# Two conditioned layers: long convolution, neighbourhood and differential attention, gated feed-forward

A Trainium2 kernel in raw Bass, and a series of changes to it. Each change is traced through the code, then its result is given.

Each of `DEPTH = 2` layers runs on five engine queues that are ordered by hand-written semaphores and drains. The sync queue loads 48 modulation strips into three `ada` slots and the weight strips into two `wraw` slots; GpSimd splits each weight strip into `whi` and `wlo`, and the Tensor engine multiplies them three ways into PSUM. The layer then runs a spectral long convolution, a neighbourhood attention, a differential attention with queries `daq` and keys `dak`, a gated merge through `macc`, and a feed-forward block through `gact`. The Scalar engine copies, exponentiates and rounds, and the Vector engine multiplies, reduces and subtracts. SBUF buffers made by `at` share bytes between phases, so each reuse must be ordered by a wait or a drain.

## The inputs

The reference program's inputs, by name, type and shape:

~~~text
x_prompt: float32 [1, 128, 1024]
x_sample: float32 [1, 512, 1024]
cache_na_k: float32 [1, 2, 128, 8, 64]
cache_na_v: float32 [1, 2, 128, 8, 64]
cache_da_k: float32 [1, 2, 128, 8, 64]
cache_da_v: float32 [1, 2, 128, 8, 64]
c: float32 [1, 1024]
c_ctx: float32 [1024]
w_ada: float32 [2, 1024, 6144]
b_ada: float32 [2, 6144]
norm_mix: float32 [2, 1024]
norm_ffn: float32 [2, 1024]
w_in: float32 [2, 1024, 7680]
hy_conv_w: float32 [2, 3, 1536]
hy_conv_b: float32 [2, 1536]
hy_filt_w1: float32 [2, 33, 64]
hy_filt_b1: float32 [2, 64]
hy_filt_w2: float32 [2, 64, 64]
hy_filt_b2: float32 [2, 64]
hy_filt_w3: float32 [2, 64, 2048]
hy_filt_freq: float32 [2, 64]
hy_bias: float32 [2, 2, 512]
na_rpb: float32 [2, 8, 15, 31]
da_lambda: float32 [2, 4, 32]
da_subln: float32 [2, 64]
w_lift: float32 [2, 3, 512, 1024]
w_out: float32 [2, 1024, 1024]
w_ffn_in: float32 [2, 1024, 5632]
w_ffn_out: float32 [2, 2816, 1024]
norm_final: float32 [1024]
~~~

## The kernel

This version passes the check below. Parts that the changes do not touch are left out, as marked.

~~~python
import math
from contextlib import ExitStack
import numpy as np
import concourse.bass as bass
from concourse import mybir
F32 = mybir.dt.float32
F32R = mybir.dt.float32r
BF16 = mybir.dt.bfloat16
ALU = mybir.AluOpType
ACT = mybir.ActivationFunctionType
AX = mybir.AxisListType.X
DEPTH = 2
D = 1024
KD = D // 128
C = 128
L = 512
T = C + L
HALF = T // 2
NT = T // 128
BW = 512
KB = BW // 128
HEADS = 8
GW = 64
ROWS = L // GW
BLK = 16
DFF = 2816
KF = DFF // 128
KFH = KF // 2
FEAT = 33
HID = 64
EPS = 1e-6
NEG = -1e30
DA_SCALE = 32 ** -0.5
TW = T + 2
LAT0 = C + 1
N_UHY, N_NA, N_DA, N_MERGE, N_OUT = 12, 12, 12, 36, 8
N_FIN, N_FOUT = 2 * KFH, KFH
S_UHY = 0
S_NA = S_UHY + N_UHY
S_DA = S_NA + N_NA
S_MERGE = S_DA + N_DA
S_OUT = S_MERGE + N_MERGE
S_FFN = S_OUT + N_OUT
STRIPS = S_FFN + 2 * (N_FIN + N_FOUT)
N_ADA = 6 * KD
ADA_SLOTS = 3
NA_BLOCKS = [[0, 1], [0, 1, 2], [1, 2, 3], [2, 3]]
NA_BIAS0 = [2, 1, 1, 0]
MASK0 = [0, 2, 5, 8]
P_BADA, P_NMIX, P_NFFN, P_CW, P_CB, P_HB, P_END = 0, 48, 56, 64, 100, 112, 120
R_SUB, R_LAM, R_LI, R_END = 0, 64, 192, 194
W_LA, W_LB, W_CA, W_CB, W_EPS, W_M0, W_END = 0, 1, 2, 3, 4, 5, 7
def build(nc, a):
    ctx = ExitStack()
    with ctx:
        def sem(name):
            return ctx.enter_context(nc.semaphore(name))
        top = [-(-nc.sbuf_base // 32) * 32]
        def keep(name, shape, dt):
            size = int(np.prod(shape[1:])) * (2 if dt == BF16 else 4)
            t = nc.alloc_sbuf_tensor_at(name, list(shape), dt, offset=top[0])
            top[0] += -(-size // 32) * 32
            return t
# ... lines 64 to 91 left out
        def at(name, kib, shape, dt=F32):
            size = int(np.prod(shape[1:])) * (2 if dt == BF16 else 4)
            off = base + int(round(kib * 1024))
            assert off % 4 == 0 and off + size <= nc.sbuf_usable_end, (name, off + size)
            return nc.alloc_sbuf_tensor_at(name, list(shape), dt, offset=off)
# ... lines 97 to 142 left out
        NRPB = 7 * 31 + 48
        rpbr = at("rpbr", 131.5, [128, HEADS, NRPB])
        nap = [at(f"nap{i}", 140 + 2 * i, [128, 512]) for i in range(2)]
        napt = [at(f"napt{i}", 144 + 2 * i, [128, 4, 128]) for i in range(2)]
        nkout = at("nkout", 148, [128, BW])
        daq = at("daq", 71, [128, KB, T])
        dak = at("dak", 81, [128, KB, T])
        yda_hi = at("yda_hi", 71, [128, KB, T], F32R)
        yda_lo = at("yda_lo", 81, [128, KB, T], F32R)
        dav = at("dav", 91, [128, NT, BW])
        dao = at("dao", 111.5, [128, NT, BW])
        dckt = at("dckt", 121.5, [128, BW])
        dcv = at("dcv", 123.5, [128, BW])
        dckz = at("dckz", 125.5, [128, 2, KB, 128])
        dkz = at("dkz", 129.5, [128, 2, KB, 128])
        dp1 = [at(f"dp1{i}", 133.5 + 5 * i, [128, 640]) for i in range(2)]
        dp2 = [at(f"dp2{i}", 136 + 5 * i, [128, 640]) for i in range(2)]
        dpt = [at(f"dpt{i}", 143.5 + 2.5 * i, [128, 5, 128]) for i in range(2)]
        dsw = at("dsw", 143.5, [128, L])
        draw = [at(f"draw{i}", 133.5 + 2.5 * i, [128, T]) for i in range(2)]
        dkout = at("dkout", 148.5, [128, BW])
        dosq = at("dosq", 125.5, [128, NT, BW])
        mghi = at("mghi", 111.5, [128, KD, T], F32R)
        mglo = at("mglo", 131.5, [128, KD, T], F32R)
        sig = [at(f"sig{i}", 91 + 2.5 * i, [128, T]) for i in range(2)]
        macc = [at(f"macc{i}", 96 + 2.5 * i, [128, T]) for i in range(2)]
        ahi = at("ahi", 57.5, [128, KFH, T], F32R)
        alo = at("alo", 86, [128, KFH, T], F32R)
        silu = [at(f"silu{i}", 114.5 + 2.5 * i, [128, T]) for i in range(2)]
        gact = [at(f"gact{i}", 119.5 + 2.5 * i, [128, T]) for i in range(2)]
        xo = at("xo", 57.5, [128, KD, T])
        yo = at("yo", 77.5, [128, NT, D])
        PS = ctx.enter_context(nc.psum_tensor("PS", [128, 8, 512], F32))
        PSF = PS[:, :, :].rearrange("p b n -> p (b n)")
        spectra = nc.dram_tensor("spectra", [2, NT, 128, 3, BW], F32, kind="Internal").ap()
        def pair(p):
            return PS[:, 2 * p:2 * p + 2, 0:HALF]
        def halves(ap):
            return ap.rearrange("p (h n) -> p h n", h=2)
        s_const = sem("consts_in")
        w_in = [sem(f"strip_in{i}") for i in range(2)]
        w_split = sem("strip_split")
        w_used = sem("strip_used")
        s_ada_turn = sem("ada_starts")
        s_turn = sem("split_starts")
        ada_in = [sem(f"ada_in{i}") for i in range(ADA_SLOTS)]
        ada_used = sem("ada_used")
        s_xT = sem("x_turned")
        s_xev = sem("x_kept")
        s_csig = sem("cond_sigmoid")
        s_cs = sem("cond_silu")
        s_merged_free = sem("merged_free")
        s_cleared = sem("layer_sems_cleared")
        s_out = sem("outputs_out")
# ... lines 197 to 248 left out
        s_yna = sem("yna_done")
        s_dq = sem("da_qk_sum")
        s_dqe = sem("da_qk_raw")
        s_drope = sem("da_rope")
        s_dv = sem("da_v_sum")
        s_dve = sem("da_v_kept")
        s_dcache = sem("da_cache_in")
        s_dct = sem("da_turned")
        s_dce = sem("da_turn_kept")
        s_dkz = sem("da_own_keys")
        s_lamv = sem("lambda_dots")
        s_lame = sem("lambda_exp")
        s_ds = sem("da_scores")
        s_dm = sem("da_max")
        s_dp = sem("da_probs")
        s_da = sem("da_diff")
        s_dt = sem("da_diff_turned")
        s_dpt = sem("da_pt_ready")
        s_dpv = sem("da_pv")
# ... lines 268 to 295 left out
        def end_layer(eng, lay, clears=False):
            eng.drain().then_inc(s_layer_end, 1)
            if clears:
                eng.wait_ge(s_layer_end, 3)
                eng.sem_clear(layer_sems)
                eng.sem_inc(s_cleared, 1)
            eng.wait_ge(s_cleared, lay + 1)
        block = ctx.enter_context(nc.Block())
        def grid(ap):
            return ap.rearrange("p (r b c) -> p b r c", r=ROWS, b=4)
        def rows_of(ap):
            return ap.rearrange("p (r c) -> p r c", c=BLK)
        def blocks_of(ap):
            return ap.rearrange("p (b r c) -> p b r c", b=4, c=BLK)
        @block.sync
        def _(sp):
            for dst, src in ((xin[:, :, :], a["x_in"]), (ident[:, :], a["ident"]), (cin[:, :, :], a["cond"]),
                             (identb[:, :], a["identb"]), (ones[:, :], a["ones"]), (maskb[:, :, :], a["maskb"]),
                             (ropec[:, :], a["ropec"]), (ropes[:, :], a["ropes"]), (wcol[:, :], a["wcol"]),
                             (nfin[:, :], a["nfin"])):
                sp.dma_start(dst, src).then_inc(s_const, 16)
            with sp.Fori(0, DEPTH) as lay:
                with sp.Fori(0, N_ADA // ADA_SLOTS) as i:
                    for j in range(ADA_SLOTS):
                        n = lay * N_ADA + i * ADA_SLOTS + j
                        sp.wait_ge(s_merged_free, lay)
                        sp.sem_inc(s_ada_turn, 1)
                        sp.wait_ge(ada_used, n + 1)
                        sp.dma_start(ada[j][:, :, :].rearrange("p k n -> p (k n)"),
                                     a["w_ada"][n]).then_inc(ada_in[j], 16)
                with sp.Fori(0, STRIPS // 2) as i:
                    for j in range(2):
                        n = lay * STRIPS + i * 2 + j
                        sp.wait_ge(w_split, n + 1)
                        sp.dma_start(wraw[j][:, :, :].rearrange("p k n -> p (k n)"),
                                     a["w_strips"][n]).then_inc(w_in[j], 16)
        @block.gpsimd
        def _(pool):
            pool.sem_inc(w_split, 2)
            with pool.Fori(0, DEPTH * STRIPS // 2) as i:
                for j in range(2):
                    pool.wait_ge(w_in[j], 16 * (i + 1))
                    pool.wait_ge(w_used, 2 * i + j + 1)
                    pool.sem_inc(s_turn, 1)
                    raw, hi, lo = (w[j][:, :, :].rearrange("p k n -> p (k n)") for w in (wraw, whi, wlo))
                    nc.gpsimd.tensor_scalar(hi, raw, 1.0, None, ALU.mult)
                    pool.drain()
                    nc.gpsimd.tensor_tensor(lo, raw, hi, ALU.subtract).then_inc(w_split, 1)
        @block.tensor
        def _(pe):
            pe.sem_inc(w_used, 2)
            pe.sem_inc(ada_used, ADA_SLOTS)
            def tiles_of(lay, idx, slot, work):
                pe.wait_ge(w_split, lay * STRIPS + idx + 3)
                for t, (kt, hi, lo, p, start, stop, done) in enumerate(work):
                    out = pair(p)
                    for m, (w, mv) in enumerate(((whi, hi), (whi, lo), (wlo, hi))):
                        for h in range(2):
                            ins = pe.matmul(out[:, h, :], w[slot][:, kt, :], mv[:, h * HALF:(h + 1) * HALF],
                                            start=start and m == 0, stop=stop and m == 2)
                    if done is not None:
                        ins.then_inc(done, 1)
                pe.drain().then_inc(w_used, 1) if done is not None else ins.then_inc(w_used, 1)
            def h_work(p, done, n=KD):
                return [(k, hhi[:, k, :], hlo[:, k, :], p, k == 0, k == KD - 1,
                         done if k == KD - 1 else None) for k in range(KD)]
            def v_strips(lay, idx0, done, free):
                pe.wait_ge(*free)
# ... lines 364 to 377 left out
            def norm_sums(waits):
                for k in range(KD):
                    pe.wait_ge(s_sq, waits + k + 1)
                    for h in range(2):
                        ins = pe.matmul(PS[:, h, 0:HALF], ones[:, :], sq[k % 2][:, h * HALF:(h + 1) * HALF],
                                        start=(k == 0), stop=(k == KD - 1))
                    ins.then_inc(s_ss, 1)
# ... lines 385 to 395 left out
            with pe.Fori(0, DEPTH) as lay:
# ... lines 397 to 399 left out
                def ada_strips(n):
                    for _ in range(n):
                        m = ada_n[0]
                        if m == N_ADA:
                            return
                        ada_n[0] += 1
                        j = m % ADA_SLOTS
                        pe.wait_ge(ada_in[j], 16 * (lay * (N_ADA // ADA_SLOTS) + m // ADA_SLOTS + 1))
                        for k in range(KD):
                            ins = pe.matmul(PS[:, 7, 2 * m:2 * m + 2], ada[j][:, k, :], cs[:, k, :],
                                            start=(k == 0), stop=(k == KD - 1))
                        ins.then_inc(ada_used, 1)
# ... lines 412 to 424 left out
                for n in range(4 * NT):
# ... lines 426 to 428 left out
                    pe.matmul(PS[:, n % 4, :], farg[:, i * 128:(i + 1) * 128], fw3[:, q, :],
                              start=True, stop=True).then_inc(s_hmm, 1)
                    if n % 2:
                        ada_strips(1)
# ... lines 433 to 535 left out
                def na_scores(n):
# ... lines 537 to 542 left out
                    if qb == 0:
                        pe.matmul(out[:, 0:128], q, nak[r0:r0 + 64, ch, 0:C],
                                  start=True, stop=True).then_inc(s_ns, 1)
                        return
                    j = qb - 1
# ... lines 548 to 553 left out
                    pe.matmul(out[:, cache0:cache0 + 128], q, nckT[r0:r0 + 64, ch, :],
                              start=True, stop=True).then_inc(s_ns, 1)
                def na_turn(n):
                    qb = n // HEADS
                    nk = 1 if qb == 0 else len(NA_BLOCKS[qb - 1]) + 1
                    pe.wait_ge(s_np, n + 1)
                    if n >= 2:
                        pe.wait_ge(s_npt, n - 1)
                    for i in range(nk):
                        ins = pe.transpose(PS[:, 2 + n % 2, i * 128:(i + 1) * 128],
                                           nap[n % 2][:, i * 128:(i + 1) * 128], ident[:, :])
                    ins.then_inc(s_nt, 1)
# ... lines 566 to 603 left out
                for c in range(KB):
                    ins = pe.transpose(PS[:, 6, c * 128:(c + 1) * 128], dckt[:, c * 128:(c + 1) * 128], ident[:, :])
                ins.then_inc(s_dct, 1)
                pe.wait_ge(s_drope, 8)
                for c in range(KB):
                    ins = pe.transpose(PS[:, 7, c * 128:(c + 1) * 128], dak[:, c, 0:C], ident[:, :])
                ins.then_inc(s_dct, 1)
                pe.wait_ge(s_dve, 5)
                pe.wait_ge(s_dce, 2)
                pe.wait_ge(s_dkz, 1)
                def da_scores(n):
                    qb, h = n // HEADS, n % HEADS
                    if n >= 2:
                        pe.wait_ge(s_dp, n - 1)
                        pe.wait_ge(s_dpt, n - 1)
                    b = 3 * (n % 2)
                    for m in range(2):
                        f0 = h * 64 + m * 32
                        r0, ch = f0 % 128, f0 // 128
                        q = daq[r0:r0 + 32, ch, qb * 128:(qb + 1) * 128]
                        r1 = r0 - 32 * m
                        own = (dkz if qb == 0 else dckz)[r1:r1 + 64, m, ch, :]
                        if qb:
                            pe.matmul(PS[:, b + 2 * m, :], q, dak[r0:r0 + 32, ch, C:T], start=True, stop=True)
                        ins = pe.matmul(PS[:, b + 1, 384 * m:384 * m + 128],
                                        daq[r1:r1 + 64, ch, qb * 128:(qb + 1) * 128], own, start=True, stop=True)
                    ins.then_inc(s_ds, 1)
                def da_turn(n):
                    qb = n // HEADS
                    pe.wait_ge(s_da, n + 1)
                    if n >= 1:
                        pe.wait_ge(s_dpt, n)
                    if qb:
                        for i in range(4):
                            pe.transpose(PS[:, 6, i * 128:(i + 1) * 128], dp1[n % 2][:, i * 128:(i + 1) * 128],
                                         ident[:, :])
                    pe.transpose(PS[:, 3 * (n % 2) + 1, 128:256], dp1[n % 2][:, 512:640],
                                 ident[:, :]).then_inc(s_dt, 1)
                def da_pv(n):
                    qb, h = n // HEADS, n % HEADS
                    pe.wait_ge(s_dpt, n + 1)
                    if h == 0 and qb >= 1:
                        pe.wait_ge(s_do, qb)
                    hc = slice(h * 64, (h + 1) * 64)
                    vs = [(4, dav[:, 0, hc])] if qb == 0 else \
                        [(i, dav[:, 1 + i, hc]) for i in range(4)] + [(4, dcv[:, hc])]
                    for r, (i, v) in enumerate(vs):
                        ins = pe.matmul(PS[:, 7, hc], dpt[n % 2][:, i, :], v, start=(r == 0), stop=(r == len(vs) - 1))
                    ins.then_inc(s_dpv, 1)
# ... lines 653 to 699 left out
                    def ffn_in(i, j, slot):
                        pe.wait_ge(s_gact, f * KFH + i * 2 + j + 1)
                        for u in range(2):
                            tiles_of(lay, s0 + (i * 2 + j) * 2 + u, (slot + u) % 2,
                                     h_work(2 * j + u, s_fi if u else None))
# ... lines 705 to 732 left out
        def _(act):
            A = nc.scalar.activation
            def norm_squares(waits, xwait):
                for k in range(KD):
                    if xwait is not None:
                        act.wait_ge(xwait[0], xwait[1] + k + 1)
                    if k >= 2:
                        act.wait_ge(s_ss, waits + k - 1)
                    A(sq[k % 2][:, :], x[:, k, :], ACT.Square).then_inc(s_sq, 1)
            def norm_root(waits):
                act.wait_ge(s_ss, waits + KD)
                A(halves(rstd[:, :]), PS[:, 0:2, 0:HALF], ACT.Sqrt, bias=wcol[:, W_EPS:W_EPS + 1],
                  scale=1.0 / D).then_inc(s_rt, 1)
            def norm_apply(waits, which):
                shift = 24 * which
                for k in range(KD):
                    act.wait_ge(s_t, waits + k + 1)
                    if k >= 2:
                        act.wait_ge(s_h, waits + k - 1)
                    for sgm, cols in enumerate((slice(0, C), slice(C, T))):
                        A(hf[k % 2][:, cols], tn[k % 2][:, cols], ACT.Identity,
                          bias=mod[:, shift + k, sgm:sgm + 1], scale=amod[:, which, k, sgm:sgm + 1])
                    act.drain()
                    A(hhi[:, k, :], hf[k % 2][:, :], ACT.Copy).then_inc(s_hi, 1)
            act.wait_ge(s_const, 160)
            A(csig[:, :, :], cin[:, :, :], ACT.Sigmoid).then_inc(s_csig, 1)
            act.wait_ge(s_xev, 2 * NT)
            with act.Fori(0, DEPTH) as lay:
# ... lines 761 to 797 left out
                                s_spout[buf % 2], 16)
                act.wait_ge(s_l1, 1)
                norm_squares(0, None)
                norm_root(0)
                act.wait_ge(s_modr, 1)
                norm_apply(0, 0)
                for b in range(2):
                    act.wait_ge(s_spout[b], 16 * 5)
                for b in range(2):
                    for col in (0, LAT0, LAT0 + 1 + L):
                        nc.scalar.activation(rawu[b][:, col:col + 1], ones[:, 0:1], ACT.Copy, scale=0.0)
                act.wait_ge(s_h, 8)
                for n in range(12):
                    act.wait_ge(s_u, n + 1)
                    if n >= 2:
                        act.wait_ge(s_uconv, n - 1)
                    r = rawu[n % 2]
                    g = grid(r[:, LAT0 + 1:LAT0 + 1 + L])
                    p0, p1 = PS[:, 2 * (n % 4), :], PS[:, 2 * (n % 4) + 1, :]
                    A(r[:, 1:1 + C], p0[:, 0:C], ACT.Copy)
                    A(g[:, 0], rows_of(p0[:, C:C + 128]), ACT.Copy)
                    A(g[:, 1, 0:4], rows_of(p0[:, C + 128:HALF]), ACT.Copy)
                    A(g[:, 1, 4:8], rows_of(p1[:, 0:64]), ACT.Copy)
                    A(g[:, 2:4], p1[:, 64:HALF].rearrange("p (b r c) -> p b r c", b=2, c=BLK),
                      ACT.Copy).then_inc(s_uraw, 1)
                for o in range(2):
                    def load_spectrum(s):
                        fc = FC_ORDER[s]
                        parts = 3 if fc < 2 else 2
                        u = 5 * o + s
                        if u >= 2:
                            act.wait_ge(s_y, u - 1)
                        act.dma_start(hld[u % 2][:, 0:parts, :], spectra[o, fc, :, 0:parts, :]).then_inc(
                            s_hld[u % 2], 16)
                    load_spectrum(0)
                    load_spectrum(1)
                    for i in range(NT):
                        act.wait_ge(s_ztm, 5 * o + i + 1)
                        A(zt[:, i, :], PS[:, i % 4, :], ACT.Copy).then_inc(s_zt, 1)
                    for s in range(2, NT):
                        load_spectrum(s)
                    for c in range(KB):
# ... lines 840 to 843 left out
                        A(ztmp[c % 2][:, 0:T + 1], uhy[:, c, 0:T + 1], ACT.Copy,
                          scale=par[:, P_HB + 4 * o + c:P_HB + 4 * o + c + 1]).then_inc(s_zb, 1)
                        if o == 1:
                            act.wait_ge(s_zn, 4 * o + c + 1)
                            if c == 0:
                                act.wait_ge(s_z, 10)
                            A(yhy_hi[:, c, 0:C], ztmp[c % 2][:, 0:C], ACT.Copy)
                            A(blocks_of(yhy_hi[:, c, C:T]), grid(ztmp[c % 2][:, LAT0:LAT0 + L]), ACT.Copy).then_inc(s_yhi, 1)
                act.wait_ge(s_yhy, 4)
                act.dma_start(nckt[:, :], a["cache_na_k"][lay]).then_inc(s_ncache, 16)
                act.dma_start(ncv[:, :], a["cache_na_v"][lay]).then_inc(s_ncache, 16)
                act.dma_start(rpbr[:, :, :], a["rpb"][lay]).then_inc(s_ncache, 16)
                for n in range(8):
                    act.wait_ge(s_nq, n + 1)
                    dst, sc = (naq, 0.125) if n < 4 else (nak, 1.0)
                    A(halves(dst[:, n % 4, :]), pair(n % 4), ACT.Copy, scale=sc).then_inc(s_nqe, 1)
                act.wait_ge(s_nv, 1)
                for i in range(NT):
                    A(nav[:, i, :], PS[:, i, :], ACT.Copy).then_inc(s_nve, 1)
                act.wait_ge(s_nve, 1)
                act.dma_start(a["new_na_v"][lay], nav[:, 0, :]).then_inc(s_ko, 16)
                act.wait_ge(s_nct, 1)
                A(nckT[:, :, :].rearrange("p c n -> p (c n)"), PS[:, 6, :], ACT.Copy).then_inc(s_nce, 1)
                act.wait_ge(s_nct, 2)
                A(nkout[:, :], PS[:, 7, :], ACT.Copy).then_inc(s_nce, 1)
                act.wait_ge(s_nce, 2)
                act.dma_start(a["new_na_k"][lay], nkout[:, :]).then_inc(s_ko, 16)
# ... lines 871 to 879 left out
                for qb in range(NT):
                    act.wait_ge(s_noT, qb + 1)
                    src = PS[:, 6 + qb % 2, :]
                    A(yna_hi[:, :, qb * 128:(qb + 1) * 128], src.rearrange("p (c n) -> p c n", c=KB),
                      ACT.Copy).then_inc(s_nyhi, 1)
                act.wait_ge(s_yna, 5)
                act.wait_ge(s_ko, 16 * 2)
# ... lines 887 to 890 left out
                for n in range(8):
                    act.wait_ge(s_dq, n + 1)
                    if n >= 2:
                        act.wait_ge(s_drope, n - 1)
                    A(halves(draw[n % 2][:, :]), pair(n % 4), ACT.Copy).then_inc(s_dqe, 1)
                act.wait_ge(s_dv, 1)
                for i in range(NT):
                    A(dav[:, i, :], PS[:, i, :], ACT.Copy).then_inc(s_dve, 1)
                act.wait_ge(s_dve, 1)
                act.dma_start(a["new_da_v"][lay], dav[:, 0, :]).then_inc(s_ko, 16)
                act.wait_ge(s_dct, 1)
                for m in range(2):
                    ins = A(dckz[:, m].rearrange("p c n -> p (c n)"), PS[:, 6, :], ACT.Copy,
                            scale=wcol[:, W_M0 + m:W_M0 + m + 1])
                ins.then_inc(s_dce, 1)
                act.wait_ge(s_dct, 2)
                A(dkout[:, :], PS[:, 7, :], ACT.Copy).then_inc(s_dce, 1)
                act.wait_ge(s_dce, 2)
                act.dma_start(a["new_da_k"][lay], dkout[:, :]).then_inc(s_ko, 16)
                def da_exp(n):
                    qb, b = n // HEADS, 3 * (n % 2)
                    act.wait_ge(s_dm, n + 1)
                    if n >= 2:
                        act.wait_ge(s_dt, n - 1)
# ... lines 915 to 917 left out
                    q = 2 * (n % 2)
                    A(dp1[n % 2][:, lo1:640], s1, ACT.Exp, bias=nmx[:, q:q + 1], scale=DA_SCALE,
                      accum_out=sums[:, 0, n:n + 1])
                    A(dp2[n % 2][:, 0:hi2], s2, ACT.Exp, bias=nmx[:, q + 1:q + 2], scale=DA_SCALE,
                      accum_out=sums[:, 1, n:n + 1]).then_inc(s_dp, 1)
                def da_keep(n):
                    qb = n // HEADS
                    act.wait_ge(s_dt, n + 1)
                    if n >= 2:
                        act.wait_ge(s_dpv, n - 1)
                    if qb:
                        A(dpt[n % 2][:, 0:4, :].rearrange("p i n -> p (i n)"), PS[:, 6, :], ACT.Copy)
                    A(dpt[n % 2][:, 4, :], PS[:, 3 * (n % 2) + 1, 128:256], ACT.Copy).then_inc(s_dpt, 1)
                for n in range(40):
                    da_exp(n)
# ... lines 933 to 936 left out
                A(ssq[:, :], ssq[:, :], ACT.Sqrt, bias=wcol[:, W_EPS:W_EPS + 1],
                  scale=1.0 / 64).then_inc(s_dsr, 1)
                for qb in range(NT):
                    act.wait_ge(s_doT, qb + 1)
                    A(yda_hi[:, :, qb * 128:(qb + 1) * 128], PS[:, qb % 2, :].rearrange("p (c n) -> p c n", c=KB),
                      ACT.Copy).then_inc(s_dyhi, 1)
                act.wait_ge(s_ko, 16 * 4)
                with act.Fori(0, 4) as i:
# ... lines 945 to 950 left out
                    for m in range(2):
                        act.wait_ge(s_macc, i * 2 + m + 1)
                        A(mghi[:, 2 * i + m, :], macc[m][:, :], ACT.Copy).then_inc(s_mhi, 1)
                norm_squares(8, (s_x, 0))
                norm_root(8)
                norm_apply(8, 1)
                for f in range(2):
                    if f:
                        act.wait_ge(s_xf, 8)
                    def ffn_act(i, j):
                        c = f * KFH + i * 2 + j
                        act.wait_ge(s_fi, c + 1)
                        act.wait_ge(s_gact, c + 1)
                        A(halves(silu[j][:, :]), pair(2 * j), ACT.Silu).then_inc(s_silu, 1)
                        act.wait_ge(s_gact, c + 3)
                        A(ahi[:, i * 2 + j, :], gact[j][:, :], ACT.Copy).then_inc(s_ahi, 1)
                    with act.Fori(0, KFH // 2) as i:
                        for j in range(2):
# ... lines 969 to 974 left out
        def _(dve):
            V = nc.vector
# ... lines 977 to 980 left out
                def low(k):
                    dve.wait_ge(s_hi, waits + k + 1)
                    V.tensor_tensor(hlo[:, k, :], hf[k % 2][:, :], hhi[:, k, :], ALU.subtract).then_inc(s_h, 1)
# ... lines 984 to 997 left out
            with dve.Fori(0, DEPTH) as lay:
# ... lines 999 to 1021 left out
                def even_odd(o):
                    for i in range(NT):
                        V.tensor_tensor(heo[:, i, 0, :], hfull[:, i, 2 * o, :], hfull[:, i, 2 * o + 1, :], ALU.add)
                        ins = V.tensor_tensor(heo[:, i, 1, :], hfull[:, i, 2 * o, :], hfull[:, i, 2 * o + 1, :],
                                              ALU.subtract)
                    ins.then_inc(s_heo, 1)
# ... lines 1028 to 1057 left out
                    V.scalar_tensor_tensor(u, r[:, 0:T + 1], par[:, P_CW + n:P_CW + n + 1], u, ALU.mult, ALU.add)
                    dve.drain()
                    V.scalar_tensor_tensor(u, r[:, 2:T + 3], par[:, P_CW + 24 + n:P_CW + 25 + n], u,
                                           ALU.mult, ALU.add).then_inc(s_uconv, 1)
                for o in range(2):
                    for s, fc in enumerate(FC_ORDER):
                        u = 5 * o + s
                        dve.wait_ge(s_z, u + 1)
                        dve.wait_ge(s_hld[u % 2], 16 * (u // 2 + 1))
                        dve.drain()
                        zr, zs = PS[:, 2 * (s % 2), :], PS[:, 2 * (s % 2) + 1, :]
                        h = hld[u % 2]
                        for t, (z, part) in enumerate(((zr, 0), (zs, 1), (zr, 1), (zs, 2 if fc < 2 else 0))):
                            V.tensor_tensor(yt[:, t, :], z, h[:, part, :], ALU.mult)
                        dve.drain()
                        V.tensor_tensor(yr[s % 2][:, 0, :], yt[:, 0, :], yt[:, 1, :], ALU.subtract)
                        V.tensor_tensor(yr[s % 2][:, 1, :], yt[:, 2, :], yt[:, 3, :], ALU.add).then_inc(s_y, 1)
                    for c in range(KB):
                        t = ztmp[c % 2]
                        dve.wait_ge(s_zb, 4 * o + c + 1)
                        dve.wait_ge(s_inv, 5 * o + 5)
                        V.scalar_tensor_tensor(t[:, 0:C], PS[:, 2, c * 128:(c + 1) * 128],
                                               linv[:, 8 * o + c:8 * o + c + 1], t[:, 0:C], ALU.mult, ALU.add)
                        V.scalar_tensor_tensor(t[:, LAT0:LAT0 + L], PS[:, 4 + c, :],
                                               linv[:, 8 * o + 4 + c:8 * o + 5 + c], t[:, LAT0:LAT0 + L],
                                               ALU.mult, ALU.add)
# ... lines 1084 to 1101 left out
                def na_max(n):
# ... lines 1103 to 1117 left out
                    dve.drain()
                    V.tensor_scalar(nmx[:, n % 2:n % 2 + 1], m, -1.0, None, ALU.mult).then_inc(s_nm, 1)
                def na_keep(n):
                    qb = n // HEADS
                    nk = 1 if qb == 0 else len(NA_BLOCKS[qb - 1]) + 1
                    dve.wait_ge(s_nt, n + 1)
                    if n >= 2:
                        dve.wait_ge(s_npv, n - 1)
                    V.tensor_copy(napt[n % 2][:, 0:nk, :].rearrange("p b n -> p (b n)"),
                                  PS[:, 2 + n % 2, 0:nk * 128]).then_inc(s_npt, 1)
                def na_out(qb):
                    dve.wait_ge(s_npv, 8 * qb + 8)
                    V.reciprocal(rsum[:, 0, 8 * qb:8 * qb + 8], sums[:, 0, 8 * qb:8 * qb + 8])
                    dve.drain()
                    V.tensor_tensor(nao[:, qb, :].rearrange("p (h d) -> p h d", h=HEADS),
                                    PS[:, 4 + qb % 2, :].rearrange("p (h d) -> p h d", h=HEADS),
                                    rsum[:, 0, 8 * qb:8 * qb + 8].unsqueeze(2).broadcast_to([128, HEADS, 64]),
                                    ALU.mult).then_inc(s_no, 1)
# ... lines 1136 to 1157 left out
                for n in range(8):
                    dst, r = (daq, daq, daq, daq, dak, dak, dak, dak)[n], draw[n % 2]
                    dve.wait_ge(s_dqe, n + 1 + 4)
                    dve.drain()
                    V.stream_shuffle(dsw[:, :], r[:, C:T], [i ^ 1 for i in range(32)])
                    V.tensor_copy(dst[:, n % 4, 0:C], r[:, 0:C])
                    V.tensor_tensor(dst[:, n % 4, C:T], r[:, C:T], ropec[:, :], ALU.mult)
                    dve.drain()
                    V.tensor_tensor(dsw[:, :], dsw[:, :], ropes[:, :], ALU.mult)
                    dve.drain()
                    V.tensor_tensor(dst[:, n % 4, C:T], dst[:, n % 4, C:T], dsw[:, :], ALU.add).then_inc(s_drope, 1)
                dve.drain()
                for m in range(2):
                    ins = V.tensor_scalar(dkz[:, m], dak[:, :, 0:C], wcol[:, W_M0 + m:W_M0 + m + 1], None, ALU.mult)
                ins.then_inc(s_dkz, 1)
                def da_max(n):
                    qb, b, q = n // HEADS, 3 * (n % 2), 2 * (n % 2)
                    dve.wait_ge(s_ds, n + 1)
                    lo1, hi2 = (0, 640) if qb else (512, 128)
                    V.tensor_reduce(mx[:, q:q + 1], PSF[:, 512 * b + lo1:512 * b + 640], AX, ALU.max)
                    V.tensor_reduce(mx[:, q + 1:q + 2],
                                    PSF[:, 512 * (b + 1) + 384:512 * (b + 1) + 384 + hi2], AX, ALU.max)
                    dve.drain()
                    V.tensor_scalar(nmx[:, q:q + 2], mx[:, q:q + 2], -DA_SCALE, None, ALU.mult).then_inc(s_dm, 1)
                def da_diff(n):
                    qb, q = n // HEADS, 2 * (n % 2)
# ... lines 1184 to 1195 left out
                def da_out(qb):
                    dve.wait_ge(s_dpv, 8 * qb + 8)
                    V.reciprocal(rsum[:, 0, 8 * qb:8 * qb + 8], sums[:, 0, 8 * qb:8 * qb + 8])
                    dve.drain()
                    V.tensor_tensor(dao[:, qb, :].rearrange("p (h d) -> p h d", h=HEADS),
                                    PS[:, 7, :].rearrange("p (h d) -> p h d", h=HEADS),
                                    rsum[:, 0, 8 * qb:8 * qb + 8].unsqueeze(2).broadcast_to([128, HEADS, 64]),
                                    ALU.mult).then_inc(s_do, 1)
# ... lines 1204 to 1228 left out
                for qb in range(NT):
                    dve.wait_ge(s_dyhi, qb + 1)
                    cols = slice(qb * 128, (qb + 1) * 128)
                    V.tensor_tensor(yda_lo[:, :, cols], PS[:, qb % 2, :].rearrange("p (c n) -> p c n", c=KB),
                                    yda_hi[:, :, cols], ALU.subtract).then_inc(s_yda, 1)
                with dve.Fori(0, 4) as i:
                    for b in range(3):
                        for m in range(2):
                            g = i * 6 + b * 2 + m
                            if b == 0:
                                dve.drain()
                            dve.wait_ge(s_lift, g + 1)
                            dve.wait_ge(s_sig, g + 1 + 2)
                            if b == 0:
                                ins = V.tensor_tensor(halves(macc[m][:, :]), halves(sig[m][:, :]), pair(m), ALU.mult)
                            else:
                                ins = V.tensor_tensor(halves(sig[m][:, :]), halves(sig[m][:, :]), pair(m), ALU.mult)
                                dve.drain()
                                ins = V.tensor_tensor(macc[m][:, :], macc[m][:, :], sig[m][:, :], ALU.add)
                            ins.then_inc(s_lused, 1)
                            if b == 2:
                                dve.drain().then_inc(s_macc, 1)
                    for m in range(2):
                        dve.wait_ge(s_mhi, i * 2 + m + 1)
                        V.tensor_tensor(mglo[:, 2 * i + m, :], macc[m][:, :], mghi[:, 2 * i + m, :],
                                        ALU.subtract).then_inc(s_mg, 1)
                def add_to_x(m, p, gate, done):
                    p0, p1 = PS[:, 2 * p, :], PS[:, 2 * p + 1, :]
                    for src, cols, sgm in ((p0[:, 0:C], slice(0, C), 0), (p0[:, C:HALF], slice(C, HALF), 1),
                                           (p1[:, 0:HALF], slice(HALF, T), 1)):
                        ins = V.scalar_tensor_tensor(x[:, m, cols], src, mod[:, gate + m, sgm:sgm + 1],
                                                     x[:, m, cols], ALU.mult, ALU.add)
                    ins.then_inc(done, 1)
                for m in range(KD):
                    dve.wait_ge(s_o, m + 1)
                    add_to_x(m, m % 4, 16, s_x)
                dve.drain().then_inc(s_merged_free, 1)
                norm_apply(8, 2)
                for f in range(2):
                    def ffn_mul(i, j):
                        c = f * KFH + i * 2 + j
                        dve.drain()
                        dve.wait_ge(s_silu, c + 1)
                        V.tensor_tensor(halves(gact[j][:, :]), halves(silu[j][:, :]), pair(2 * j + 1),
                                        ALU.mult).then_inc(s_gact, 1)
                        dve.wait_ge(s_ahi, c + 1)
                        V.tensor_tensor(alo[:, i * 2 + j, :], gact[j][:, :], ahi[:, i * 2 + j, :],
                                        ALU.subtract).then_inc(s_act, 1)
                    with dve.Fori(0, KFH // 2) as i:
                        for j in range(2):
                            ffn_mul(i, j)
                    ffn_mul(KFH // 2, 0)
                    for m in range(KD):
                        dve.wait_ge(s_f, f * 8 + m + 1)
                        add_to_x(m, m % 4, 40, s_xf)
                end_layer(dve, lay, clears=True)
            dve.wait_ge(s_rt, 1)
            V.reciprocal(rstd[:, :], rstd[:, :])
# ... lines 1287 to 1294 left out
        @block.sync
        def _(sp):
            for n in range(2 * NT):
                i, g = n // 2, n % 2
                sp.wait_ge(s_yo, n + 1)
                sp.dma_start(a["y"][:, i, g * 512:(g + 1) * 512], yo[:, i, g * 512:(g + 1) * 512]).then_inc(s_out, 16)
            sp.wait_ge(s_out, 16 * 10)
SPECTRA = [("A", 0), ("B", 0), ("alt", 0), ("A", 1), ("B", 1), ("alt", 1),
           ("A", 2), ("B", 2), ("A", 3), ("B", 3), ("A", 4), ("B", 4)]
FC_ORDER = [1, 2, 3, 4, 0]
MAGIC = 1.5 * 2.0 ** 23
def _two_pi_parts():
    rest, parts = 2 * math.pi, []
    for bits in (10, 10):
        scale = 2.0 ** (bits - math.ceil(math.log2(rest)))
        part = math.floor(rest * scale) / scale
        parts.append(part)
        rest -= part
    return parts + [float(np.float32(rest))]
TWO_PI = _two_pi_parts()
PI_BELOW = float(np.nextafter(np.float32(math.pi), np.float32(0)))
def grid_rows(src):
    return bass.AP(src.tensor, src.offset, [list(src.ap[0]), [31, ROWS], [1, BLK]])
TOKENS = np.arange(L).reshape(ROWS, 4, BLK).transpose(1, 0, 2).reshape(-1)
def constants():
# ... lines 1320 to 1323 left out
    def tables(size):
        k = np.arange(size)
        ang = np.pi * ((k[:, None] * k[None, :]) % (2 * size)) / size
        cos, sin = np.cos(ang).astype(f), np.sin(ang).astype(f)
        fwd, inv = sin.copy(), sin.copy()
        fwd[:, 0] = inv[0, :] = 1 - 2 * (k % 2)
        return cos, fwd, inv
# ... lines 1331 to 1335 left out
    for size in (C, L):
        pos = np.arange(size, dtype=f)
        t = pos / f(size)
        bands = np.linspace(1e-4, 15, 16).astype(f)
        ang = f(2 * math.pi / size) * pos[:, None] * bands[None, :]
        feats.append(np.concatenate([t[:, None], np.cos(ang), -np.sin(ang)], axis=-1).astype(f))
        deltas = np.linspace(math.log(1e-2) / 1.5, math.log(1e-2) / 0.3, BW).astype(f)
        decays.append(np.exp(-t[:, None] * np.abs(deltas)[None, :]).astype(f))
    n["feats"] = np.ascontiguousarray(np.concatenate(feats).T)
    n["decay"] = np.ascontiguousarray(np.concatenate(decays).reshape(NT, 128, BW).transpose(1, 0, 2))
    wc = np.zeros((128, W_END), f)
    for col, size in ((W_LA, L), (W_CA, C)):
        wc[:, col] = wc[:, col + 1] = 1.0 / size
        wc[0, col], wc[0, col + 1] = 0.5 / size, 0.0
    wc[:, W_EPS] = EPS
    for m in range(2):
        wc[:, W_M0 + m] = (np.arange(128) // 32) % 2 == m
    n["wcol"] = wc
    pos = np.arange(L)[TOKENS]
    inv = (10000.0 ** (-np.arange(8, dtype=f) / 8)).astype(f)
    ang = np.concatenate([(pos // GW).astype(f)[:, None] * inv, (pos % GW).astype(f)[:, None] * inv], axis=-1)
    p = np.arange(128)
    n["ropec"] = np.ascontiguousarray(np.cos(ang).astype(f)[:, (p % 32) // 2].T)
    sign = np.where(p % 2 == 0, -1.0, 1.0).astype(f)
    n["ropes"] = np.ascontiguousarray((np.sin(ang).astype(f)[:, (p % 32) // 2] * sign).T)
    col = lambda b: BLK * b + np.arange(128) % BLK
    mask = np.zeros((128, 10, 128), f)
    for j, blocks in enumerate(NA_BLOCKS):
        cq = col(j)
        c0 = np.clip(cq - BLK // 2, 0, GW - BLK)
        for r, b in enumerate(blocks):
# ... lines 1367 to 1372 left out
def kernel(**inputs):
# ... lines 1374 to 1382 left out
    def chunks(v):
        v = v.reshape(v.shape[:-1] + (-1, 128))
        return np.moveaxis(v, -1, 0).reshape(128, -1)
    def cols(w, c0, k=KD):
        return w[:, c0:c0 + 128].reshape(k, 128, 128).transpose(1, 0, 2).reshape(128, -1)
# ... lines 1388 to 1436 left out
    for k, v in n.items():
        v = np.ascontiguousarray(v)
        arrays[f"in_{k}"] = v
        aps[k] = nc.dram_tensor(f"in_{k}", v.shape, mb.dt.from_np(v.dtype), kind="ExternalInput").ap()
    for k, s in outs.items():
        aps[k] = nc.dram_tensor(f"out_{k}", s, mb.dt.float32, kind="ExternalOutput").ap()
# ... lines 1443 to 1451 left out
~~~

## The check

Each version is built for the chip and then run in the instruction-level simulator with its race detector on. The run must end, and the outputs must be finite and agree with the reference within bounds. A version can fail by a data race (a PSUM bank conflict among them), a semaphore race, a deadlock, NaN or inf, wrong values, a read of memory that it has not written, or a refusal by the build. The simulator fills memory that was never written with NaN and refuses most reads of bytes that still belong to an earlier tile.

## Change 1, to the kernel above

~~~diff
--- before.py
+++ after.py
@@ -1235,8 +1235,6 @@
                     for b in range(3):
                         for m in range(2):
                             g = i * 6 + b * 2 + m
-                            if b == 0:
-                                dve.drain()
                             dve.wait_ge(s_lift, g + 1)
                             dve.wait_ge(s_sig, g + 1 + 2)
                             if b == 0:
@@ -1267,7 +1265,6 @@
                 for f in range(2):
                     def ffn_mul(i, j):
                         c = f * KFH + i * 2 + j
-                        dve.drain()
                         dve.wait_ge(s_silu, c + 1)
                         V.tensor_tensor(halves(gact[j][:, :]), halves(silu[j][:, :]), pair(2 * j + 1),
                                         ALU.mult).then_inc(s_gact, 1)
~~~

The change removes two `dve.drain()` calls, one before the `b == 0` step of the merge loop and one at the head of `ffn_mul`. Two things are to be checked: whether the `b == 0` write of `macc[m]` is ordered after the earlier subtraction that reads `macc[m]` for `mglo`, and whether the write of `gact[j]` is ordered after the earlier subtraction that reads `gact[j]` for `alo`.

In a merge trip each `m` ends its last step with `dve.drain().then_inc(s_macc, 1)`. After the second of these drains come two subtractions, which read `macc[0]` and then `macc[1]`; each is counted on `s_mg`. The next trip opens with the multiply that writes `macc[0]`, behind `dve.wait_ge(s_lift, g + 1)` and `dve.wait_ge(s_sig, g + 1 + 2)`. Neither wait names `s_mg`, and Vector's last drain stands before the subtractions. At `i = 1`, `g = 6`, the write of `macc[0]` is therefore not synchronized with trip 0's read of it. The queue does put the `m = 1` subtraction between them; it is the detector's rule that is broken.

For `gact[j]`, within one `f`, call `c` overwrites what subtraction `c - 2` read. Multiply `c - 1` is queued behind that subtraction, and the Trainium skill (PSUM) calls this queue strict FIFO. That multiply releases the `ahi` copy, for which call `c - 1` waits with `s_ahi` at `c`. At `c = 11` and `c = 12`, the first calls of `f = 1`, the last readers are subtractions 10 and 9, and `act.wait_ge(s_xf, 8)` serves the same end. This place holds, so the data race is at `macc[0]`.

Verdict: it fails with a data race.

Result: the version failed with a data race.

~~~text
RaceCondition: Single-core race (core 0)
WRITE(macc0_166) without proper synchronization with prior op READ(macc0_166) which is DVE instruction #783, but this WRITE is only synchronized with DVE instructions through #782.
Prior Instruction I-9565 : DVE TensorTensor out=[dt.float32r@mglo_163_set:R[DVE_tmp_9572][[5120, 128], [1, 640]]] in=[dt.float32@macc0_166_set:[[640, 128], [1, 640]], dt.float32r@mghi_162_set:R[DVE_tmp_9570][[5120, 128], [1, 640]]] op=AluOpType.subtract  update:S[merged_done]++1
Current Instruction I-9522 : DVE TensorTensor wait:S[gate_sigmoid]>=R[DVE_tmp_9519] out=[dt.float32@macc0_166_set:[[640, 128], [1, 640]]] in=[dt.float32@sig0_164_set:[[640, 128], [1, 640]], dt.float32@PS_set:[[4096, 128], [512, 2], [1, 320]]] op=AluOpType.mult  update:S[lift_used]++1
~~~

## Change 2, to the kernel above

~~~diff
--- before.py
+++ after.py
@@ -49,7 +49,7 @@
 MASK0 = [0, 2, 5, 8]
 P_BADA, P_NMIX, P_NFFN, P_CW, P_CB, P_HB, P_END = 0, 48, 56, 64, 100, 112, 120
 R_SUB, R_LAM, R_LI, R_END = 0, 64, 192, 194
-W_LA, W_LB, W_CA, W_CB, W_EPS, W_M0, W_END = 0, 1, 2, 3, 4, 5, 7
+W_LA, W_LB, W_CA, W_CB, W_EPS, W_END = 0, 1, 2, 3, 4, 5
 def build(nc, a):
     ctx = ExitStack()
     with ctx:
@@ -153,15 +153,14 @@
         dao = at("dao", 111.5, [128, NT, BW])
         dckt = at("dckt", 121.5, [128, BW])
         dcv = at("dcv", 123.5, [128, BW])
-        dckz = at("dckz", 125.5, [128, 2, KB, 128])
-        dkz = at("dkz", 129.5, [128, 2, KB, 128])
-        dp1 = [at(f"dp1{i}", 133.5 + 5 * i, [128, 640]) for i in range(2)]
-        dp2 = [at(f"dp2{i}", 136 + 5 * i, [128, 640]) for i in range(2)]
-        dpt = [at(f"dpt{i}", 143.5 + 2.5 * i, [128, 5, 128]) for i in range(2)]
-        dsw = at("dsw", 143.5, [128, L])
-        draw = [at(f"draw{i}", 133.5 + 2.5 * i, [128, T]) for i in range(2)]
-        dkout = at("dkout", 148.5, [128, BW])
-        dosq = at("dosq", 125.5, [128, NT, BW])
+        dckT = at("dckT", 125.5, [128, KB, 128])
+        dp1 = [at(f"dp1{i}", 127.5 + 5 * i, [128, 640]) for i in range(2)]
+        dp2 = [at(f"dp2{i}", 130 + 5 * i, [128, 640]) for i in range(2)]
+        dpt = [at(f"dpt{i}", 137.5 + 2.5 * i, [128, 5, 128]) for i in range(2)]
+        draw = [at(f"draw{i}", 142.5 + 2.5 * i, [128, T]) for i in range(2)]
+        dsw = at("dsw", 147.5, [128, L])
+        dkout = at("dkout", 149.5, [128, BW])
+        dosq = at("dosq", 127.5, [128, NT, BW])
         mghi = at("mghi", 111.5, [128, KD, T], F32R)
         mglo = at("mglo", 131.5, [128, KD, T], F32R)
         sig = [at(f"sig{i}", 91 + 2.5 * i, [128, T]) for i in range(2)]
@@ -255,7 +254,6 @@
         s_dcache = sem("da_cache_in")
         s_dct = sem("da_turned")
         s_dce = sem("da_turn_kept")
-        s_dkz = sem("da_own_keys")
         s_lamv = sem("lambda_dots")
         s_lame = sem("lambda_exp")
         s_ds = sem("da_scores")
@@ -610,7 +608,6 @@
                 ins.then_inc(s_dct, 1)
                 pe.wait_ge(s_dve, 5)
                 pe.wait_ge(s_dce, 2)
-                pe.wait_ge(s_dkz, 1)
                 def da_scores(n):
                     qb, h = n // HEADS, n % HEADS
                     if n >= 2:
@@ -621,12 +618,10 @@
                         f0 = h * 64 + m * 32
                         r0, ch = f0 % 128, f0 // 128
                         q = daq[r0:r0 + 32, ch, qb * 128:(qb + 1) * 128]
-                        r1 = r0 - 32 * m
-                        own = (dkz if qb == 0 else dckz)[r1:r1 + 64, m, ch, :]
+                        own = (dak[r0:r0 + 32, ch, 0:C] if qb == 0 else dckT[r0:r0 + 32, ch, :])
                         if qb:
                             pe.matmul(PS[:, b + 2 * m, :], q, dak[r0:r0 + 32, ch, C:T], start=True, stop=True)
-                        ins = pe.matmul(PS[:, b + 1, 384 * m:384 * m + 128],
-                                        daq[r1:r1 + 64, ch, qb * 128:(qb + 1) * 128], own, start=True, stop=True)
+                        ins = pe.matmul(PS[:, b + 1, 384 * m:384 * m + 128], q, own, start=True, stop=True)
                     ins.then_inc(s_ds, 1)
                 def da_turn(n):
                     qb = n // HEADS
@@ -899,10 +894,7 @@
                 act.wait_ge(s_dve, 1)
                 act.dma_start(a["new_da_v"][lay], dav[:, 0, :]).then_inc(s_ko, 16)
                 act.wait_ge(s_dct, 1)
-                for m in range(2):
-                    ins = A(dckz[:, m].rearrange("p c n -> p (c n)"), PS[:, 6, :], ACT.Copy,
-                            scale=wcol[:, W_M0 + m:W_M0 + m + 1])
-                ins.then_inc(s_dce, 1)
+                A(dckT[:, :, :].rearrange("p c n -> p (c n)"), PS[:, 6, :], ACT.Copy).then_inc(s_dce, 1)
                 act.wait_ge(s_dct, 2)
                 A(dkout[:, :], PS[:, 7, :], ACT.Copy).then_inc(s_dce, 1)
                 act.wait_ge(s_dce, 2)
@@ -1064,7 +1056,6 @@
                         u = 5 * o + s
                         dve.wait_ge(s_z, u + 1)
                         dve.wait_ge(s_hld[u % 2], 16 * (u // 2 + 1))
-                        dve.drain()
                         zr, zs = PS[:, 2 * (s % 2), :], PS[:, 2 * (s % 2) + 1, :]
                         h = hld[u % 2]
                         for t, (z, part) in enumerate(((zr, 0), (zs, 1), (zr, 1), (zs, 2 if fc < 2 else 0))):
@@ -1166,10 +1157,6 @@
                     V.tensor_tensor(dsw[:, :], dsw[:, :], ropes[:, :], ALU.mult)
                     dve.drain()
                     V.tensor_tensor(dst[:, n % 4, C:T], dst[:, n % 4, C:T], dsw[:, :], ALU.add).then_inc(s_drope, 1)
-                dve.drain()
-                for m in range(2):
-                    ins = V.tensor_scalar(dkz[:, m], dak[:, :, 0:C], wcol[:, W_M0 + m:W_M0 + m + 1], None, ALU.mult)
-                ins.then_inc(s_dkz, 1)
                 def da_max(n):
                     qb, b, q = n // HEADS, 3 * (n % 2), 2 * (n % 2)
                     dve.wait_ge(s_ds, n + 1)
@@ -1235,8 +1222,6 @@
                     for b in range(3):
                         for m in range(2):
                             g = i * 6 + b * 2 + m
-                            if b == 0:
-                                dve.drain()
                             dve.wait_ge(s_lift, g + 1)
                             dve.wait_ge(s_sig, g + 1 + 2)
                             if b == 0:
@@ -1267,7 +1252,6 @@
                 for f in range(2):
                     def ffn_mul(i, j):
                         c = f * KFH + i * 2 + j
-                        dve.drain()
                         dve.wait_ge(s_silu, c + 1)
                         V.tensor_tensor(halves(gact[j][:, :]), halves(silu[j][:, :]), pair(2 * j + 1),
                                         ALU.mult).then_inc(s_gact, 1)
@@ -1348,8 +1332,6 @@
         wc[:, col] = wc[:, col + 1] = 1.0 / size
         wc[0, col], wc[0, col + 1] = 0.5 / size, 0.0
     wc[:, W_EPS] = EPS
-    for m in range(2):
-        wc[:, W_M0 + m] = (np.arange(128) // 32) % 2 == m
     n["wcol"] = wc
     pos = np.arange(L)[TOKENS]
     inv = (10000.0 ** (-np.arange(8, dtype=f) / 8)).astype(f)
~~~

The change replaces the masked 64-row keys `dckz` and `dkz` with 32-row slices of `dckT` and `dak`, moves neighbouring buffers, and removes several Vector drains. Two things are to be checked: whether the writes of `yt`, `macc[m]` and `gact[j]` are ordered after earlier reads of them, and whether the two `own` matmuls of `da_scores` may write bank `b + 1` from different row groups.

Step `s` writes `yt` with four products, drains, and then reads it: the subtraction reads parts 0 and 1 and carries no increment, and the addition increments `s_y`. Step 1 of `o = 0` waits for `s_z` at 2 and `s_hld[1]` at 16. `load_spectrum(1)` asks for no `s_y`, because `if u >= 2` is false. Neither wait speaks of step 0's subtraction, and the last drain precedes it, so the write of `yt[:, 0, :]` races that read.

`macc[m]` has the same gap: its write waits on `s_lift` and `s_sig`, while the earlier read counts on `s_mg`. `gact[j]` holds: within one `f`, `s_ahi` at `c` follows multiply `c - 1`, which is queued behind subtraction `c - 2`, and the calls of `f = 1` come after `act.wait_ge(s_xf, 8)`.

The `own` matmuls start at rows 0 or 64 for `m = 0` and 32 or 96 for `m = 1`, and both write bank `b + 1` on all partitions. The Trainium skill (PSUM) says that different row tiles cannot access one bank at the same time, so this is a second fault on the chip. The convolution precedes attention and merge, so the data race on `yt` is met first.

Verdict: it fails with a data race.

Result: the version failed with a data race.

~~~text
RaceCondition: Single-core race (core 0)
WRITE(yt_120) without proper synchronization with prior op READ(yt_120) which is DVE instruction #154, but this WRITE is only synchronized with DVE instructions through #153.
Prior Instruction I-8353 : DVE TensorTensor out=[dt.float32@yr0_118_set:[[1024, 128], [1, 512]]] in=[dt.float32@yt_120_set:[[2048, 128], [1, 512]], dt.float32@yt_120_set+512:[[2048, 128], [1, 512]]] op=AluOpType.subtract 
Current Instruction I-8357 : DVE TensorTensor wait:S[spectrum_in1]>=16 out=[dt.float32@yt_120_set:[[2048, 128], [1, 512]]] in=[dt.float32@PS_set+1024:[[4096, 128], [1, 512]], dt.float32@hld1_122_set:[[1536, 128], [1, 512]]] op=AluOpType.mult 
~~~

## Change 3, to the kernel above

~~~diff
--- before.py
+++ after.py
@@ -1064,7 +1064,6 @@
                         u = 5 * o + s
                         dve.wait_ge(s_z, u + 1)
                         dve.wait_ge(s_hld[u % 2], 16 * (u // 2 + 1))
-                        dve.drain()
                         zr, zs = PS[:, 2 * (s % 2), :], PS[:, 2 * (s % 2) + 1, :]
                         h = hld[u % 2]
                         for t, (z, part) in enumerate(((zr, 0), (zs, 1), (zr, 1), (zs, 2 if fc < 2 else 0))):
@@ -1166,10 +1165,6 @@
                     V.tensor_tensor(dsw[:, :], dsw[:, :], ropes[:, :], ALU.mult)
                     dve.drain()
                     V.tensor_tensor(dst[:, n % 4, C:T], dst[:, n % 4, C:T], dsw[:, :], ALU.add).then_inc(s_drope, 1)
-                dve.drain()
-                for m in range(2):
-                    ins = V.tensor_scalar(dkz[:, m], dak[:, :, 0:C], wcol[:, W_M0 + m:W_M0 + m + 1], None, ALU.mult)
-                ins.then_inc(s_dkz, 1)
                 def da_max(n):
                     qb, b, q = n // HEADS, 3 * (n % 2), 2 * (n % 2)
                     dve.wait_ge(s_ds, n + 1)
@@ -1235,11 +1230,10 @@
                     for b in range(3):
                         for m in range(2):
                             g = i * 6 + b * 2 + m
-                            if b == 0:
-                                dve.drain()
                             dve.wait_ge(s_lift, g + 1)
                             dve.wait_ge(s_sig, g + 1 + 2)
                             if b == 0:
+                                dve.drain()
                                 ins = V.tensor_tensor(halves(macc[m][:, :]), halves(sig[m][:, :]), pair(m), ALU.mult)
                             else:
                                 ins = V.tensor_tensor(halves(sig[m][:, :]), halves(sig[m][:, :]), pair(m), ALU.mult)
@@ -1267,8 +1261,8 @@
                 for f in range(2):
                     def ffn_mul(i, j):
                         c = f * KFH + i * 2 + j
+                        dve.wait_ge(s_silu, c + 1)
                         dve.drain()
-                        dve.wait_ge(s_silu, c + 1)
                         V.tensor_tensor(halves(gact[j][:, :]), halves(silu[j][:, :]), pair(2 * j + 1),
                                         ALU.mult).then_inc(s_gact, 1)
                         dve.wait_ge(s_ahi, c + 1)
~~~

The change removes the drain before the `yt` products and the block that fills `dkz` and increments `s_dkz`, and moves two other drains behind their waits. Two things are to be checked: whether the writes of `yt` are ordered after the previous step's reads of it, and whether `pe.wait_ge(s_dkz, 1)` is satisfied and `dkz` is written before `da_scores` reads it.

The four products of a step write `yt[:, 0, :]` to `yt[:, 3, :]`. After a drain the subtraction reads parts 0 and 1 without any increment, and the addition reads parts 2 and 3 and increments `s_y`. At `o = 0`, `s = 1` the next write of `yt[:, 0, :]` stands behind `s_z` at 2 and `s_hld[1]` at 16. The second count comes from `load_spectrum(1)`, which skips its `s_y` wait because `u` is 1. Vector's last drain lies before the subtraction, so neither a wait nor a drain orders the new write after that read.

For the keys, the removed block both wrote `dkz` and carried `ins.then_inc(s_dkz, 1)`, while `pe.wait_ge(s_dkz, 1)` stays. The Tensor queue would stop in front of `da_scores(0)`. `s_ds` would stay 0, so `da_max(0)` could not pass, `s_dm` would stay 0, and `da_exp(0)` would stop too. That is a second fault.

The two moved drains still precede the writes of `macc[m]` and `gact[j]`. The convolution runs before the differential attention in layer 0, so the check meets the data race on `yt` first.

Verdict: it fails with a data race.

Result: the version failed with a data race.

~~~text
RaceCondition: Single-core race (core 0)
WRITE(yt_120) without proper synchronization with prior op READ(yt_120) which is DVE instruction #154, but this WRITE is only synchronized with DVE instructions through #153.
Prior Instruction I-8356 : DVE TensorTensor out=[dt.float32@yr0_118_set:[[1024, 128], [1, 512]]] in=[dt.float32@yt_120_set:[[2048, 128], [1, 512]], dt.float32@yt_120_set+512:[[2048, 128], [1, 512]]] op=AluOpType.subtract 
Current Instruction I-8360 : DVE TensorTensor wait:S[spectrum_in1]>=16 out=[dt.float32@yt_120_set:[[2048, 128], [1, 512]]] in=[dt.float32@PS_set+1024:[[4096, 128], [1, 512]], dt.float32@hld1_122_set:[[1536, 128], [1, 512]]] op=AluOpType.mult 
~~~

## Change 4, to the kernel above

~~~diff
--- before.py
+++ after.py
@@ -315,11 +315,10 @@
                              (nfin[:, :], a["nfin"])):
                 sp.dma_start(dst, src).then_inc(s_const, 16)
             with sp.Fori(0, DEPTH) as lay:
+                sp.wait_ge(s_merged_free, lay)
                 with sp.Fori(0, N_ADA // ADA_SLOTS) as i:
                     for j in range(ADA_SLOTS):
                         n = lay * N_ADA + i * ADA_SLOTS + j
-                        sp.wait_ge(s_merged_free, lay)
-                        sp.sem_inc(s_ada_turn, 1)
                         sp.wait_ge(ada_used, n + 1)
                         sp.dma_start(ada[j][:, :, :].rearrange("p k n -> p (k n)"),
                                      a["w_ada"][n]).then_inc(ada_in[j], 16)
@@ -336,7 +335,6 @@
                 for j in range(2):
                     pool.wait_ge(w_in[j], 16 * (i + 1))
                     pool.wait_ge(w_used, 2 * i + j + 1)
-                    pool.sem_inc(s_turn, 1)
                     raw, hi, lo = (w[j][:, :, :].rearrange("p k n -> p (k n)") for w in (wraw, whi, wlo))
                     nc.gpsimd.tensor_scalar(hi, raw, 1.0, None, ALU.mult)
                     pool.drain()
@@ -1235,11 +1233,10 @@
                     for b in range(3):
                         for m in range(2):
                             g = i * 6 + b * 2 + m
-                            if b == 0:
-                                dve.drain()
                             dve.wait_ge(s_lift, g + 1)
                             dve.wait_ge(s_sig, g + 1 + 2)
                             if b == 0:
+                                dve.drain()
                                 ins = V.tensor_tensor(halves(macc[m][:, :]), halves(sig[m][:, :]), pair(m), ALU.mult)
                             else:
                                 ins = V.tensor_tensor(halves(sig[m][:, :]), halves(sig[m][:, :]), pair(m), ALU.mult)
@@ -1267,8 +1264,8 @@
                 for f in range(2):
                     def ffn_mul(i, j):
                         c = f * KFH + i * 2 + j
+                        dve.wait_ge(s_silu, c + 1)
                         dve.drain()
-                        dve.wait_ge(s_silu, c + 1)
                         V.tensor_tensor(halves(gact[j][:, :]), halves(silu[j][:, :]), pair(2 * j + 1),
                                         ALU.mult).then_inc(s_gact, 1)
                         dve.wait_ge(s_ahi, c + 1)
~~~

The change hoists the `s_merged_free` wait out of the inner `ada` loop, removes the increments of `s_ada_turn` and `s_turn`, and moves two Vector drains behind their waits. Two things are to be checked: whether every load into `ada[j]` is ordered after the releases counted by `s_merged_free` and `ada_used`, and whether no wait or ordering depends on `s_ada_turn` or `s_turn`.

`ada_used` starts at `ADA_SLOTS`, 3, and rises by one with the last matmul of each strip, so `sp.wait_ge(ada_used, n + 1)` asks that strips 0 to `n - 3` have been used. A layer has 48 strips, a multiple of 3, so strip `n - 3` was the last in `ada[j]`. `s_merged_free` rises once per layer behind `dve.drain()` and counts across layers; its wait is 0 in layer 0 and 1 in layer 1. The sync queue now passes it once, ahead of 16 trips of three loads. Every `dma_start` of the layer stands behind it, and the queue stops at the same point as when the first load asked.

`s_ada_turn` and `s_turn` were raised before a load or a split, so they marked a start and no data, and no printed line waits on either. Readers of `ada[j]` wait on `ada_in[j]`, Pool waits on `w_in[j]` and `w_used`, and strip readers wait on `w_split`; none of these counts changes.

Both moved drains still stand between the earlier subtractions and the writes of `macc[m]` and `gact[j]`, now directly before the multiplies. Every reuse stays ordered.

Verdict: it passes the check.

Result: the version passed the check.
